# A change to a kernel

A Trainium2 kernel in raw Bass. Each change is traced through the code before it is run; then its result is given, and at the end why.

## The inputs

From the reference program:

~~~python
D_MODEL = 1024
BATCH = 1
SEQ = 256
DEPTH = 2
HEAD_DIM = 64
A_HEADS = 8
A_KV = 2
B_HEADS = 8
B_KV = 2
C_HEADS = 4
C_KV = 2
C_V_DIM = 2 * HEAD_DIM
WINDOW = 128
BLOCK = 128
GRID_W = 64
ROPE_THETA = 10000.0
NUM_BUCKETS = 32
MAX_DISTANCE = 128
N_BIAS_HEADS = B_HEADS + C_HEADS
D_FF = 2816
N_BRANCH = 3
BRANCH_WIDTH = 512
EPS = 1e-6
A_Q_W = A_HEADS * HEAD_DIM
A_KV_W = A_KV * HEAD_DIM
B_Q_W = B_HEADS * HEAD_DIM
B_KV_W = B_KV * HEAD_DIM
C_Q_W = C_HEADS * 2 * HEAD_DIM
C_K_W = C_KV * 2 * HEAD_DIM
C_V_W = C_KV * C_V_DIM
IN_SIZES = (A_Q_W, A_KV_W, A_KV_W, B_Q_W, B_KV_W, B_KV_W, C_Q_W, C_K_W, C_V_W, N_BRANCH * D_MODEL)
IN_COLS = sum(IN_SIZES)
CTX_LEN = 256
N_MIXERS = 2
N_FNET_LAYERS = (DEPTH + 1) // 2
N_RWKV_LAYERS = DEPTH // 2
N_VRES_LAYERS = N_RWKV_LAYERS - 1
FNET_GROUPS = 4
FNET_GROUP_DIM = D_MODEL // FNET_GROUPS
HEAD_SIZE = 64
N_HEADS = D_MODEL // HEAD_SIZE
D_DECAY_LORA = 64
D_AAA_LORA = 64
D_MV_LORA = 32
D_GATE_LORA = 128
N_DIRS = 2
def setup_inputs(seed=0):
    out = dict(first_inputs(seed))
    for name, value in second_inputs(seed + 1).items():
        if name != "x":
            out[name + "_2"] = value
    return out
def setup_inputs(seed=0):
    import zlib
    import numpy as np
    out = dict(_drawn_inputs(seed))
    spreads = {}
    factors = {'norm_ffn1': 3.62,
     'qnorm_a': 8.0,
     'knorm_a': 8.0,
     'sink_b': 33.778,
     'subln_c': 12.517,
     'norm_ffn2': 4.301,
     'ada_b_2': 4.118,
     'fnet_bo_2': 8.0,
     'rw_w1_2': 4.464,
     'rw_w2_2': 3.807,
     'rw_lnx_w_2': 3.604,
     'rw_lnx_b_2': 39.504}
    for name, (base, spread) in spreads.items():
        noise = np.random.default_rng([zlib.crc32(name.encode()), seed]).standard_normal(out[name].shape)
        drawn = base * np.exp(spread * noise) if base else spread * noise
        out[name] = __import__('jax').numpy.asarray(drawn.astype(out[name].dtype))
    for name, factor in factors.items():
        out[name] = (out[name] * factor).astype(out[name].dtype)
    return out
~~~

## The kernel

This version passes the check below. Parts that the changes do not touch are left out, as marked.

~~~python
import math
from contextlib import ExitStack
import numpy as np
import concourse.bass as bass
from concourse import mybir
F32 = mybir.dt.float32
F32R = mybir.dt.float32r
ALU = mybir.AluOpType
ACT = mybir.ActivationFunctionType
AX = mybir.AxisListType
P = 128
D = 1024
KT = D // P
SEQ = 256
TT = SEQ // P
# ... lines 16 to 23 left out
NE = 16
# ... lines 25 to 44 left out
        self.sem = sem
        self.count = 0
    def up(self):
        self.count += 1
        return self.sem, 1
# ... lines 50 to 55 left out
class Early:
# ... lines 57 to 63 left out
        self.mod = self.mod_all.rearrange("p (g c) -> p g c", g=3)
# ... lines 65 to 72 left out
    def wait(self, eng, name, n):
        eng.wait_ge(self.p.early[name].sem, n)
    def up(self, name):
        return self.p.early[name].up()
    def on_act(self, act, n):
        p = self.p
        if n == 0:
# ... lines 80 to 83 left out
            act.dma_start(self.gain, p.io["norm_final"].to_broadcast([P, D])).then_inc(*p.params_loaded.dma())
# ... lines 85 to 123 left out
    def on_dve(self, dve, n):
# ... lines 125 to 132 left out
        elif n in (4, 5):
            for g in ((0, 1), (2,))[n - 4]:
                self.wait(dve, "mod_turned", g + 1)
                p.copy_mod(dve, g, 6 + g % 2).then_inc(*self.up("mod_copied"))
# ... lines 137 to 146 left out
class Program:
    def __init__(self, nc, io, ctx):
# ... lines 149 to 156 left out
        self.ident = sb("ident", P)
        self.small = sb("small", 1024)
        self.second_mod = sb("second_modulation", 3 * NB)
        self.last = ctx.enter_context(ExitStack())
# ... lines 161 to 171 left out
        self.psum = ctx.enter_context(nc.psum_tensor("banks", [P, 8, NB], F32))
# ... lines 173 to 187 left out
        self.turned = signal("transposed_in_psum")
        self.turn_saved = signal("transposed_saved")
        self.saved = signal("bank_saved")
        self.rounded = signal("half_chunk_rounded")
        self.rest = signal("half_chunk_rest")
        self.first_half_used = signal("first_half_used")
        self.stored = signal("stored")
        self.wkv = []
        self.moe = {n: signal("moe_" + n) for n in (
            "projected row_turned normed featured logits gathered aff_ready aff_turned gate_rows gate_saved pos_ready "
# ... lines 198 to 203 stand in the diff
        self.kept_loaded = [signal(f"kept_loaded{i}") for i in range(3)]
        self.rowed = signal("row_ready")
        self.row_squared = signal("row_squared")
        self.row_meant = signal("row_mean_ready")
        self.row_rooted = signal("row_root_ready")
# ... lines 209 to 231 left out
        self.moe |= {"offset_summed": self.qk_turned, "offset_saved": self.qk_saved}
# ... lines 233 to 244 left out
    def so_far(self):
        signals = (*self.wkv, *self.moe.values(), *list(self.early.values())[:6], self.rowed, self.rounded, self.rest, self.first_half_used, self.ve, self.se, self.te,
                   self.ge, self.act_done, self.hid_done, self.turned, self.turn_saved, self.saved, self.scored,
                   self.attended, self.gated, self.chunks_used, self.params_loaded, self.consts_loaded)
        return [(s.sem, s.count) for s in signals if s.count]
    def meet(self, eng, before=None):
        waited = self.waited.setdefault(eng, {})
        for sem, count in self.so_far() if before is None else before:
            if waited.get(sem, 0) < count:
                eng.wait_ge(sem, count)
                waited[sem] = count
    def tiles(self, off, a, b):
        return self.arena[:, off:off + a * b].rearrange("p (a b) -> p a b", a=a)
    def bank(self, b, n=1):
        return self.psum[:, b:b + n, :]
# ... lines 260 to 264 left out
    def stream_weights(self):
        stream = self.io["stream"]
        @self.block.sync
        def _(sp):
# ... lines 269 to 271 left out
            with sp.Fori(1, self.chunk // RING) as turn:
                for s in range(RING):
                    sp.wait_ge(self.chunks_used.sem, turn * RING + (s + 1 - RING))
                    sp.dma_start(self.slot(s), stream[turn * RING + s]).then_inc(self.slot_loaded[s], 16)
# ... lines 276 to 307 left out
    def to_features(self, xn, hT, n_tiles, scale, shift=None):
        nc = self.nc
        groups = [(t, h) for t in range(n_tiles) for h in range(2)]
        normed, turned, saved = self.ve.count, self.turned.count, self.turn_saved.count
        @self.block.tensor
        def _(pe):
            self.meet(pe)
            pe.wait_ge(self.ve.sem, normed)
            for g, (t, h) in enumerate(groups):
                if g >= 8:
                    pe.wait_ge(self.turn_saved.sem, saved + g - 7)
# ... lines 319 to 322 left out
                last.then_inc(*self.turned.up())
        @self.block.vector
        def _(dve):
            for g, (t, h) in enumerate(groups):
                dve.wait_ge(self.turned.sem, turned + g + 1)
# ... lines 328 to 330 left out
                if shift is None:
                    ins.then_inc(*self.turn_saved.up())
                else:
                    ins.then_inc(*self.ve.up())
                    dve.wait_ge(self.ve.sem, self.ve.count)
                    nc.vector.tensor_tensor(out, out, bc(shift(t)[:, 4 * h:4 * h + 4], P), ALU.add)\
                        .then_inc(*self.turn_saved.up())
    def turn_plain(self, src_of, dst_of, n_groups, first_bank=0, n_banks=8):
        nc = self.nc
        before = (self.ve.count, self.se.count, self.ge.count)
        turned, saved = self.turned.count, self.turn_saved.count
        @self.block.tensor
        def _(pe):
            for s, n in zip((self.ve, self.se, self.ge), before):
                pe.wait_ge(s.sem, n)
            for g in range(n_groups):
                if g >= n_banks:
                    pe.wait_ge(self.turn_saved.sem, saved + g - n_banks + 1)
# ... lines 349 to 354 left out
                last.then_inc(*self.turned.up())
        @self.block.vector
        def _(dve):
            for g in range(n_groups):
                dve.wait_ge(self.turned.sem, turned + g + 1)
# ... lines 360 to 363 left out
                nc.vector.tensor_copy(dst, src).then_inc(*self.turn_saved.up())
    def project(self, lhs, n_chunks, token_tiles, banks, ready):
        nc, c0 = self.nc, self.chunk
        @self.block.tensor
        def _(pe):
            ready(pe)
            for c in range(n_chunks):
                self.wait_chunk(pe, c0 + c)
                w = self.slot(c0 + c)
                for t in token_tiles:
                    for j in range(2):
                        k = 2 * c + j
                        for half in range(2):
                            last = nc.tensor.matmul(
                                self.psum[:, banks(t) + half, :], lhs(k, t),
                                w[:, j * D + half * NB:j * D + (half + 1) * NB],
                                start=(k == 0), stop=(k == 2 * n_chunks - 1))
                last.then_inc(*self.chunks_used.up())
        self.chunk += n_chunks
# ... lines 383 to 406 left out
    def seam(self, params, n):
# ... lines 408 to 414 left out
        def wait(eng, signal, n):
            eng.wait_ge(signal.sem, base[signal] + n)
# ... lines 417 to 420 left out
        def turned(t, h):
            return self.psum[:, 4 + 2 * t + h, :].rearrange("p (k c) -> p k c", k=4)
        def on_act(act, round_half):
            def square(t):
                if finish is None:
                    act.wait_ge(self.consts_loaded.sem, consts)
                else:
                    wait(act, self.rowed, t + 1)
# ... lines 429 to 432 left out
            def high(t):
                for h in range(2):
                    wait(act, self.features, 2 * t + h + 1)
                    act.copy(part(self.h_hi, t, h), turned(t, h)).then_inc(*self.parts_high.up())
# ... lines 437 to 476 left out
        def turn(pe, t):
            wait(pe, self.row_normed, t + 1)
            for h in range(2):
                for j in range(4):
                    k = 4 * h + j
                    last = pe.transpose(self.psum[:, 4 + 2 * t + h, j * P:(j + 1) * P], xn[:, t, k * P:(k + 1) * P], self.ident[:, :])
                last.then_inc(*self.features.up())
        return on_act, on_dve, turn
    def ffn(self, stage, second, ada=None, inner=None):
# ... lines 486 to 517 left out
        def round_half(act, i):
# ... lines 519 to 523 left out
            act.copy(split[i % 4][0], source(i)).then_inc(*self.rounded.up())
# ... lines 525 to 557 left out
        def _(pe):
            def turn(n):
                pe.wait_ge(self.hid_done.sem, hid0 + n + 1)
                if n >= 2:
                    pe.wait_ge(self.hid_split.sem, ve0 + n - 1)
                for f in range(2):
                    for t in range(TT):
                        at = (f * TT + t) * P
                        last = nc.tensor.transpose(self.psum[:, 4 + n % 2, at:at + P],
                                                   hid[:, n % 2, t, f * P:(f + 1) * P], self.ident[:, :])
                last.then_inc(*self.turned.up())
            def up(n, i, t):
                hi, lo = split[i % 4]
                for j in range(2):
                    k = 2 * (i % 4) + j
                    at = k * SEQ + t * P
                    last = product(pe, self.psum[:, (n % 2) * 2 + t, :], h_hi[:, at:at + P], h_lo[:, at:at + P],
                                   hi[:, j * NB:(j + 1) * NB], lo[:, j * NB:(j + 1) * NB], k == 0, k == KT - 1)
                return last
# ... lines 577 to 681 left out
        def _(act):
            def save(n):
                act.wait_ge(self.turned.sem, turned0 + n + 1)
                nc.scalar.copy(hid_hi[:, 2 * n:2 * n + 2, :],
                               self.psum[:, 4 + n % 2, :].rearrange("p (a b) -> p a b", a=2))\
                    .then_inc(*self.turn_saved.up())
# ... lines 688 to 711 left out
        def _(dve):
            def save(n):
                dve.wait_ge(self.turn_saved.sem, tsave0 + n + 1)
                out = hid_lo[:, 2 * n:2 * n + 2, :]
                nc.vector.tensor_tensor(out, self.psum[:, 4 + n % 2, :].rearrange("p (a b) -> p a b", a=2),
                                        hid_hi[:, 2 * n:2 * n + 2, :].bitcast(F32), ALU.subtract).then_inc(*self.hid_split.up())
# ... lines 718 to 734 left out
            for i in range(UP + 4, N):
                rest_half(dve, i)
                if i == N - 2:
                    dve.wait_ge(self.added_up.sem, added0 + 1)
                    saved = self.second_mod[:, group * NB:(group + 1) * NB]
# ... lines 740 to 810 left out
    def mixer(self, layer, stage):
# ... lines 812 to 815 left out
        A = self.arena
# ... lines 817 to 844 left out
        def wait(eng, signal, n):
            eng.wait_ge(signal.sem, base[signal] + n)
# ... lines 847 to 1191 left out
        def _(dve):
# ... lines 1193 to 1244 left out
            def outputs(ph):
# ... lines 1246 to 1260 left out
                if branch == "C":
# ... lines 1262 to 1265 left out
                    dve.tensor_tensor(first, self.psum[:, 6, :].rearrange("p (h c) -> p h c", c=P), bc(rden[:, 0:4], P),
                                      ALU.mult).then_inc(*self.saved.up())
                    dve.wait_ge(ve.sem, ve.count)
                    dve.wait_ge(self.saved.sem, self.saved.count)
                    dve.tensor_tensor(out, out, tmp_c[:, t, :], ALU.add).then_inc(*ve.up())
                else:
                    dve.tensor_tensor(out.rearrange("p (h c) -> p h c", c=HD),
                                      self.psum[:, 7, :].rearrange("p (h c) -> p h c", c=HD), bc(rden, HD), ALU.mult)\
                        .then_inc(*self.saved.up())
# ... lines 1275 to 1333 left out
        def finish(dve, t):
# ... lines 1335 to 1338 left out
            last.then_inc(*self.rowed.up())
# ... lines 1340 to 1345 left out
        def _(pool):
# ... lines 1347 to 1352 left out
            for n in range(2):
# ... lines 1354 to 1356 left out
                for part in range(4):
                    o, mine = 16 * (part ^ 1), 16 * part
                    pool.tensor_tensor(turns[n][:, :, 1, mine:mine + 16], rope[:, :, 1, mine:mine + 16],
                                       g[:, o:o + 16].unsqueeze(1).to_broadcast([P, TT, 16]), ALU.mult).then_inc(*self.ge.up())
# ... lines 1361 to 1381 left out
    MOD = 34064
# ... lines 1383 to 1388 left out
    def copy_mod(self, dve, g, bank):
        src = self.psum[:, bank, :].rearrange("p (b a h r) -> p a h b r", b=4, a=2, h=2)
        for a in range(2):
            for s in range(2):
                last = dve.tensor_copy(self.modcol[:, 2 * g + a, s, :].rearrange("p (h b) -> p h b", h=2), src[:, a, :, :, s])
        return last
# ... lines 1395 to 1400 left out
    def fourier(self):
        nc, io, ve = self.nc, self.io, self.ve
        early = self.early_stage
        A = self.arena
# ... lines 1405 to 1413 left out
        gate = [A[:, 14336 + D * s:14336 + D * (s + 1)] for s in range(2)]
        mod = self.tiles(self.MOD, 3, NB)
# ... lines 1416 to 1426 left out
        def wait(eng, signal, n):
            eng.wait_ge(signal.sem, base[signal] + n)
# ... lines 1429 to 1431 left out
        def _(pe):
            def turn(t):
                wait(pe, self.row_normed, t + 1)
                for k in range(KT):
                    last = pe.transpose(self.psum[:, 2 * t + k // 4, (k % 4) * P:(k % 4 + 1) * P], xn[:, t, k * P:(k + 1) * P],
                                        self.ident[:, :])
                last.then_inc(*self.features.up())
            pe.wait_ge(self.early["ctx_featured"].sem, TT)
            pe.wait_ge(self.params_loaded.sem, early.params)
            for i, (t, g) in enumerate(first):
# ... lines 1442 to 1446 left out
                if i >= 4:
                    wait(pe, self.saved, i - 3)
# ... lines 1449 to 1458 left out
            for i, (s, g) in enumerate(second):
                if i == 0:
                    wait(pe, self.saved, len(first))
                    pe.wait_ge(self.early["gate_saved"].sem, 1)
# ... lines 1463 to 1467 left out
                if i == 4:
                    pe.wait_ge(self.early["gate_saved"].sem, 2)
                if i >= 6:
                    wait(pe, self.saved, len(first) + 2 * (i - 5))
# ... lines 1472 to 1477 left out
        def _(act):
            def square(t, n):
                if n == 0:
                    wait(act, self.rowed, t + 1)
# ... lines 1482 to 1493 left out
            def save(i):
                t, g = first[i]
                wait(act, self.te, i + 1)
                act.copy(mixed[:, t, g, :], self.psum[:, 4 + i % 4, 0:WAVES]).then_inc(*self.saved.up())
# ... lines 1498 to 1510 left out
            act.dma_start(b_o, io["fnet_bo"].to_broadcast([P, D])).then_inc(*self.params_loaded.dma())
# ... lines 1512 to 1515 left out
            for i, (s, g) in enumerate(second):
                wait(act, self.te, 16 + i + 1 + i // 4 + 1)
                for half, waves in ((1, slice(SEQ, 0, -1)), (0, slice(0, SEQ))):
                    act.copy(fT[:, 2 * g + half, s * SEQ:(s + 1) * SEQ], self.psum[:, unit_bank[i], waves]).then_inc(*self.saved.up())
        all_saved = self.saved.count
        @self.block.vector
        def _(dve):
# ... lines 1523 to 1540 left out
            def middle(i):
                s, g = second[i]
                wait(dve, self.saved, 16 + 2 * i + 1)
# ... lines 1544 to 1563 left out
            for s in range(2):
                wait(dve, self.features, 2 + s + 1)
                dve.tensor_copy(gate[s].rearrange("p (a b) -> p a b", a=2), self.bank(2 * s, 2)).then_inc(*self.early["gate_saved"].up())
# ... lines 1567 to 1570 left out
        def ready(pe, t):
            if t == 0:
                pe.wait_ge(self.saved.sem, all_saved)
                pe.wait_ge(self.parts_low.sem, all_low)
        return lambda k, t: fT[:, k, t * P:(t + 1) * P], ready, lambda t: gate[t // 2], b_o
    def experts(self, layer, lhs, ready, mix_gate, mix_bias, turn_next=None, between=None):
        nc, io = self.nc, self.io
        S = 2 if layer == 0 else 1
# ... lines 1579 to 1581 left out
        W = D // Q
        A = self.arena
# ... lines 1584 to 1598 left out
        mod = self.tiles(self.MOD, 3, NB)
        gate = mod[:, 2, 0:W]
# ... lines 1601 to 1603 left out
        scaled = st[:, 208:208 + S * KT * NE].rearrange("p (s k e) -> p s k e", s=S, k=KT) if S == 1 else \
# ... lines 1605 to 1616 left out
        before = self.so_far()
        def wait(eng, name, n):
            eng.wait_ge(self.moe[name].sem, base[name] + n)
        def up(name):
            return self.moe[name].up()
# ... lines 1622 to 1642 left out
        def halves(ap):
            return ap.rearrange("p (a b) -> p a b", a=2)
        @self.block.tensor
        def _(pe):
            def project(t, behind={}):
                ready(pe, t)
                for c in range(4):
                    if c - 1 in behind:
                        behind[c - 1]()
                    if t == 0:
                        self.wait_chunk(pe, c0 + c)
                    w = self.slot(c0 + c)
                    for j in range(2):
                        k = 2 * c + j
                        for half in range(2):
                            last = pe.matmul(self.psum[:, 2 * t + half, :], lhs(k, t),
                                             w[:, j * D + half * NB:j * D + (half + 1) * NB], start=(k == 0), stop=(k == KT - 1))
                    if t == n_t - 1:
                        last.then_inc(*self.chunks_used.up())
                if t < n_t - 1:
                    last.then_inc(*up("projected"))
            def turn_row(t):
                wait(pe, "rowed", t + 1)
                for k in range(KT):
                    last = pe.transpose(self.psum[:, 2 * t + k // 4, (k % 4) * P:(k % 4 + 1) * P],
                                        row(t)[:, k * P:(k + 1) * P], self.ident[:, :])
                last.then_inc(*up("row_turned"))
            def logits(t):
                if t == 0:
                    wait(pe, "scaled", 1)
                wait(pe, "featured", t + 1)
                for k in range(KT):
                    last = pe.matmul(self.psum[:, 0, t * NE:(t + 1) * NE], hT[:, k, t * P:(t + 1) * P], scaled[:, t // TT, k, :],
# ... lines 1676 to 1678 left out
            def offset_sums():
                wait(pe, "scaled", 1)
# ... lines 1681 to 1684 left out
            def offset_rows():
                wait(pe, "offset_saved", 1)
                for s in range(S):
                    pe.matmul(self.psum[:, offset_bank, (n_t + s) * NE:(n_t + s + 1) * NE], self.ident[0:S, s:s + 1].to_broadcast([S, P]),
                              offset_sum, start=True, stop=True)
            def spread(e):
                return table[:, e, :] if S == 2 else self.ident[0:SE, e:e + 1].to_broadcast([SE, P])
            def keep_warm(bank, n):
                for _ in range(n):
                    pe.matmul(self.psum[:, bank, :], self.ident[:, :], row(0)[:, 0:NB], start=True, stop=True)
            def gate_rows():
                for q in range(Q):
                    half, first = q * W // NB, q * W % NB
                    for s in range(S):
                        r, place = 32 * (2 + half) + s, (q * S + s) * CAP
                        last = pe.matmul(self.psum[place:place + CAP, HID, 0:W], self.ident[:, r:r + 1].to_broadcast([P, CAP]),
                                         mod[:, 2, first:first + W], start=True, stop=True)
                last.then_inc(*up("gate_rows"))
# ... lines 1703 to 1713 left out
            def sum_expert(e, t, bank, begin=0):
                for q in range(Q):
                    for s in range(S):
                        r = (q * S + s) * CAP
                        if S == 2:
                            out, first = self.psum[:, bank + 2 * s + q, 0:W], e == begin
                        else:
                            out, first = self.psum[:, bank + q, t * W:(t + 1) * W], e == 0 and t == 0
# ... lines 1722 to 1728 stand in the diff
                project(3, {0: lambda: turn_row(2), 1: lambda: logits(1), 2: offset_sums})
                logits(2)
                offset_rows()
            else:
                project(1, {1: lambda: turn_row(0), 2: offset_sums})
# ... lines 1734 to 1740 left out
            wait(pe, "aff_ready", 1)
            for t in range(TT):
                last = pe.transpose(self.psum[0:SE, 1, t * P:(t + 1) * P], aff[:, t].rearrange("p s e -> p (s e)"), self.ident[:, :])
            last.then_inc(*up("aff_turned"))
            gate_rows()
            keep_warm(7, 4 if S == 1 else 2)
            wait(pe, "pos_ready", 1)
            for t in range(TT):
                last = pe.transpose(self.psum[:, 1, 256 + t * SE:256 + (t + 1) * SE], pos[:, t * P:(t + 1) * P],
                                    self.ident[0:SE, 0:SE])
            last.then_inc(*up("pos_turned"))
            keep_warm(7, 1)
            wait(pe, "gate_saved", 1)
            for m in range(4):
                gather(0, m, 4 + m)
            for e in range(NE):
# ... lines 1757 to 1759 left out
                for c in range(12):
# ... lines 1761 to 1765 left out
                    if c == 4 and e:
                        wait(pe, "weighted", e)
                        wait(pe, "ys", e)
                        if S == 2:
# ... lines 1770 to 1773 left out
                            else:
                                if e == EARLY + 1:
                                    wait(pe, "pos_ready", 2)
# ... lines 1777 to 1781 left out
                    if c == 8:
# ... lines 1783 to 1786 left out
                        for j in range(W // P):
                            last = pe.transpose(self.psum[:, HID, j * P:(j + 1) * P], hid[:, e % 2, j * P:(j + 1) * P],
                                                self.ident[:, :])
# ... lines 1790 to 1831 left out
        def _(act):
            for t, (s, _) in enumerate(tile_of):
                wait(act, "rowed", t + 1)
# ... lines 1835 to 1847 left out
            wait(act, "gate_rows", 1)
            act.copy(gate, self.psum[:, HID, 0:W]).then_inc(*up("gate_saved"))
# ... lines 1850 to 1859 left out
            if after_ranks:
                wait(act, "pos_ready", 1)
# ... lines 1862 to 1865 left out
            for e in range(NE):
# ... lines 1867 to 1869 left out
                if e == 12 and layer:
                    act.dma_start(gain, io["final_g"].to_broadcast([P, D])).then_inc(*self.kept_loaded[2].dma())
                act.activation(silu[:, e % 2, 0:W], self.psum[:, GATE, 0:W], ACT.Silu).then_inc(*up("silu"))
                wait(act, "hid_turned", e + 1)
                act.copy(hidT[:, e % 2, 0:W], self.psum[:, HID, 0:W]).then_inc(*up("hid_saved"))
                if e < 12:
                    save_gathered(e // 4 + 1, e % 4, GATE)
            act.activation(self.small[:, 16:17], self.ident[:, 0:1], ACT.Sqrt).then_inc(*self.se.up())
            if S == 1:
                for t in range(TT):
                    act.wait_ge(self.rowed.sem, norm0[self.rowed] + t + 1)
# ... lines 1881 to 1885 left out
        def _(dve):
# ... lines 1887 to 1898 left out
            last.then_inc(*up("scaled"))
            for t in range(n_t):
# ... lines 1901 to 1907 left out
                dve.tensor_tensor(row(t), row(t), tmp[:, t % 2, :], ALU.add).then_inc(*up("rowed"))
# ... lines 1909 to 1924 left out
            dve.tensor_tensor(aff, aff, bc(by_tile[2], NE), ALU.mult).then_inc(*up("aff_ready"))
            wait(dve, "aff_turned", 1)
# ... lines 1927 to 1933 left out
            dve.tensor_tensor(pos, pos, mask, ALU.mult).then_inc(*up("pos_ready"))
# ... lines 1935 to 1950 left out
            for e in range(NE):
# ... lines 1952 to 1961 left out
                if e == 0:
                    wait(dve, "gate_saved", 1)
                dve.tensor_tensor(ys[:, e, :], self.psum[:, DOWN, 0:W], gate, ALU.mult).then_inc(*up("ys"))
# ... lines 1965 to 1968 left out
            if S == 1:
                def finish(t):
                    wait(dve, "summed", TT)
                    by_block = row(t).rearrange("p (q d) -> p q d", q=Q)
                    dve.tensor_tensor(by_block, by_block, self.psum[:, SUM:SUM + Q, t * W:(t + 1) * W], ALU.add).then_inc(*self.rowed.up())
# ... lines 1974 to 1995 left out
    def kept_places(self, layer):
        def whole(*places):
            return [[self.arena[:, o:o + CHUNK]] for o in places]
        def halves(*places):
            return [[self.arena[:, o:o + D] for o in places]]
# ... lines 2001 to 2018 left out
    def load_start(self):
        io, nc = self.io, self.nc
        @self.block.sync
        def _(sp):
# ... lines 2023 to 2025 left out
            sp.dma_start(self.ident[:, :], io["ident"]).then_inc(*self.consts_loaded.dma())
            sp.dma_start(self.ada[:, 256:512], io["c_cols"]).then_inc(*self.consts_loaded.dma())
    def row_norms(self):
# ... lines 2029 to 2032 left out
        def wait(eng, signal, n):
            eng.wait_ge(signal.sem, base[signal] + n)
        def row(t):
            return self.resid[:, t * D:(t + 1) * D]
        def square(act, n):
            t = order[n]
            wait(act, self.rowed, n + 1)
# ... lines 2040 to 2056 left out
        def rows_ready(eng, n):
            wait(eng, self.rowed, n)
        return xn, square, root, mean, norm, normed, rows_ready
    def rwkv_inputs(self, norms):
        nc, io, ve, se = self.nc, self.io, self.ve, self.se
        n_t, T4 = 4, 4 * P
        A = self.arena
# ... lines 2064 to 2071 left out
        self.halves = A[:, 16192:16194]
# ... lines 2073 to 2082 left out
        mod = self.tiles(self.MOD, 3, NB)
# ... lines 2084 to 2092 left out
        def wait(eng, signal, n):
            eng.wait_ge(signal.sem, base[signal] + n)
        mods = self.moe
        mod0 = {n: mods[n].count for n in ("aff_ready", "aff_turned", "pos_ready", "less_max", "selected", "pos_turned", "hid")}
        bias_loaded = self.kept_loaded[2].count
        def mod_wait(eng, name, n):
            eng.wait_ge(mods[name].sem, mod0[name] + n)
        @self.block.tensor
        def _(pe):
            def turn_mod(g, bank, n):
                mod_wait(pe, "aff_ready", n)
                for b in range(4):
                    last = pe.transpose(self.psum[:, bank, b * P:(b + 1) * P], mod[:, g, b * P:(b + 1) * P], self.ident[:, :])
                last.then_inc(*mods["aff_turned"].up())
            def turn(t, bank):
                normed(pe, t)
                for h in range(2):
                    for j in range(4):
                        k = 4 * h + j
                        last = pe.transpose(self.psum[:, bank + h, j * P:(j + 1) * P], xn[:, t, k * P:(k + 1) * P], self.ident[:, :])
                last.then_inc(*self.features.up())
# ... lines 2114 to 2121 left out
            def project(c0, src, tl, place, saved):
                for c in range(4):
                    mod_wait(pe, "selected", place + c + 1)
                    self.wait_chunk(pe, c0 + c)
                    w = self.slot(c0 + c)
                    for t in tl:
                        if c == 0 and saved is not None:
                            saved(t)
                        for j in range(2):
                            k = 2 * c + j
                            for half in range(2):
                                last = pe.matmul(self.psum[:, 2 * t + half, :], src[:, k, t * P:(t + 1) * P],
                                                 w[:, j * D + half * NB:j * D + (half + 1) * NB], start=(k == 0), stop=(k == KT - 1))
                        if c == 3 and t != tl[-1]:
                            last.then_inc(*self.tile_done.up())
                    last.then_inc(*self.chunks_used.up())
            def free_for_k(t):
                if t < 2:
                    wait(pe, self.saved, t + 1)
                elif t == 2:
                    mod_wait(pe, "hid", 2)
                else:
                    mod_wait(pe, "hid", 3)
                    mod_wait(pe, "pos_ready", 2)
# ... lines 2146 to 2151 left out
            mod_wait(pe, "pos_ready", 1)
            turn(3, 4)
            project(r0, first, range(2), 0, lambda t: wait(pe, self.parts_high, t + 2))
# ... lines 2155 to 2163 left out
        def values(pe, t, c):
# ... lines 2165 to 2167 left out
            if c == 0:
                wait(pe, self.saved, (5, 6, 7, 8)[t])
# ... lines 2170 to 2179 left out
        def save_values(act, t):
# ... lines 2181 to 2184 left out
            act.copy(self.v[:, t, :].rearrange("p (a b) -> p a b", a=2), self.bank(4 + 2 * (t % 2), 2)).then_inc(*self.saved.up())
        def values_saved(pe, n):
            wait(pe, self.saved, 6 + n)
        @self.block.scalar
        def _(act):
# ... lines 2190 to 2196 left out
            def evacuate(dst, t, done):
                act.wait_ge(*done)
                act.copy(dst[:, t, :].rearrange("p (a b) -> p a b", a=2), self.bank(2 * t, 2)).then_inc(*self.saved.up())
            def hidden(dst, bank, func, n):
                wait(act, self.te, n)
                act.activation(dst, self.psum[:, bank, 0:dst.shape[1]], func).then_inc(*mods["hid"].up())
# ... lines 2203 to 2219 left out
            act.dma_start(kk_row, io["k_k"].to_broadcast([P, D])).then_inc(*self.params_loaded.dma())
# ... lines 2221 to 2226 left out
        def _(dve):
# ... lines 2228 to 2232 left out
                dve.tensor_tensor(mod[:, g, :], self.second_mod[:, g * NB:(g + 1) * NB], bias, ALU.add).then_inc(*mods["aff_ready"].up())
# ... lines 2234 to 2236 left out
                dve.wait_ge(mods["pos_ready"].sem, mods["pos_ready"].count)
# ... lines 2238 to 2312 left out
            for t in range(n_t):
                wait(dve, self.saved, 2 + t + 1)
# ... lines 2315 to 2319 left out
            dve.tensor_scalar(ss, ss, 1e-12, None, ALU.add).then_inc(*mods["pos_turned"].up())
# ... lines 2321 to 2325 left out
    def rwkv_scan(self, values, save_values, values_saved):
        nc, io = self.nc, self.io
        A, ident = self.arena, self.ident
        CS = -math.exp(-0.5)
        before = self.so_far()
# ... lines 2331 to 2344 left out
        th_w, th_a, Pinv, Pex, kd, KT = (take(U) for _ in range(6))
# ... lines 2346 to 2351 left out
        W = take(U)
# ... lines 2353 to 2357 left out
        S = tiles(take(3 * HD), 3)
# ... lines 2359 to 2424 left out
        def _(pe):
# ... lines 2426 to 2452 left out
            def turn(u, b):
                if b == 0:
                    pe.wait_ge(rt_ready.sem, u + 1)
                    if u < units - 1:
                        pe.wait_ge(pc_ready.sem, u + 2)
                    else:
                        pe.wait_ge(lr_masked.sem, u)
                        pe.wait_ge(lakv_saved.sem, u)
                elif b == 2 and u < units - 1:
                    pe.wait_ge(sums_excl.sem, u + 2)
                src, made, done = ((At, at_ready, turned_a), (Bt, bt_ready, turned_b), (Kt, kt_ready, turned_k))[b]
                pe.wait_ge(made.sem, u + 1)
                for t in range(4):
                    last = pe.transpose(self.psum[:, F[b], cols(t)], src[u % 3][:, cols(t)], ident[:, :])
                last.then_inc(*done.up())
# ... lines 2468 to 2582 left out
            def step(u, s):
                t, c = order[u % 2][s]
                if s == 1:
                    pe.wait_ge(mt_saved.sem, u + 1)
                pe.wait_ge(state_ready.sem, 7 * u + s)
                for h in range(2):
                    before_it = S[half(h), s - 1, :] if s < 4 else Sbd[half(h), s - 4, half(h)]
                    last = pe.matmul(self.psum[half(h), BB + c, blk(t)], MT[half(h), c, t, :], before_it, start=False, stop=False, skip_group_check=True)
                last.then_inc(*stepped.up())
# ... lines 2592 to 2598 left out
            def output_gates():
# ... lines 2600 to 2603 left out
                last.then_inc(*self.moe["logits"].up())
# ... lines 2605 to 2688 left out
        def _(dve):
# ... lines 2690 to 2791 left out
            def mean(t):
# ... lines 2793 to 2796 left out
                dve.tensor_tensor(y, y, bc(mu[t], HD), ALU.subtract).then_inc(*self.moe["meant"].up())
            def variance(t):
                dve.wait_ge(self.moe["squared"].sem, early0["squared"] + t + 1)
                then(dve.tensor_reduce(var[t], heads(early(squares, t)), AX.X, ALU.add))
                dve.tensor_scalar(var[t], var[t], 1.0 / HD, LNX_EPS, ALU.mult, ALU.add).then_inc(*self.moe["meant"].up())
            def scale(t):
                y = heads(early(self.r, t))
                dve.wait_ge(self.moe["rooted"].sem, early0["rooted"] + t + 1)
                then(dve.reciprocal(var[t], rs[t]))
                then(dve.tensor_tensor(y, y, bc(var[t], HD), ALU.mult))
            def add_rows(t):
                y = early(self.r, t)
                dve.wait_ge(self.params_loaded.sem, rows0 + 48)
                then(dve.tensor_tensor(y, y, ln_row[:, 0:done], ALU.mult))
                dve.wait_ge(self.ge.sem, bonus0 + 2 * t + 2)
                then(dve.tensor_tensor(y, y, early(output_bonus, t), ALU.add))
# ... lines 2813 to 2819 stand in the diff
            for s in range(units + 4):
                g, f, l, b, e = (u if 0 <= u < units else None for u in (s, s - 1, s - 2, s - 3, s - 4))
                if l is not None:
                    masks(l)
                if l is not None:
                    place(l, 1)
# ... lines 2826 to 2832 left out
                    add_offsets(g)
                if s == units + 2:
                    variance(0)
                    variance(1)
                    scale(0)
                if b is not None:
# ... lines 2839 to 2849 stand in the diff
                if l is not None:
                    place(l, 3)
                    turn_x(l, 4)
                if g is not None:
                    exclude(g)
# ... lines 2855 to 2872 left out
        def _(act):
            def load_rows(i):
# ... lines 2875 to 2877 left out
                act.dma_start(prow[i % 2].rearrange("p n c -> p (n c)"), io["pair_rows"][i:i + 1, :].to_broadcast([P, 7 * P]))\
                    .then_inc(*rows_loaded[i % 2].dma())
            def copy(dst, src, ready, value, done):
                act.wait_ge(ready.sem, value)
                act.copy(dst, src).then_inc(*done.up())
# ... lines 2883 to 2922 left out
            def save_z(u, n):
                copy(Z, self.psum[:, LB:LB + 2, 0:P], z_ready, 5 * u + n, z_saved)
# ... lines 2925 to 2947 left out
            for s in range(2, units + 3):
# ... lines 2949 to 2951 left out
                if b is not None:
# ... lines 2953 to 2955 left out
                    act.copy(GW[half(1), 1], tiles(self.psum[half(0), BB + 1, :])).then_inc(*gw_saved.up())
                if s == units + 2:
                    for t in range(TT):
                        act.wait_ge(self.moe["meant"].sem, early0["meant"] + t + 1)
                        act.activation(squares[:, t, 0:done], self.r[:, t, 0:done], ACT.Square).then_inc(*self.moe["squared"].up())
                    for t in range(TT):
                        act.wait_ge(self.moe["meant"].sem, early0["meant"] + TT + t + 1)
                        act.activation(rs[t], var[t], ACT.Sqrt).then_inc(*self.moe["rooted"].up())
# ... lines 2964 to 3095 left out
        self.wkv = [y_saved, bonus_added]
    def rwkv_output(self):
        nc, io, ve, se = self.nc, self.io, self.ve, self.se
        y, out = self.r, self.tiles(6144, TT, D)
        oT = self.tiles(18432, KT, SEQ)
        ln = self.norm_rows_of_output
        bonus, squares = self.tiles(2048, TT, D), self.tiles(4096, TT, D)
        gate = self.arena[:, 28864:29888]
        mod = self.tiles(self.MOD, 3, NB)
        last_heads, last = slice(D // HD - 2, D // HD), slice(D - P, D)
        mu, var, rs = (x[:, :, last_heads] for x in self.output_norm)
        before = self.so_far()
        mods = self.moe
        names = ("aff_ready", "aff_turned", "pos_ready", "gate_rows", "gate_saved", "rooted", "squared", "meant", "rowed",
# ... lines 3110 to 3115 stand in the diff
            return mods[name].up()
        def heads(ap):
# ... lines 3118 to 3149 stand in the diff
            wait(act, "meant", 1)
            act.activation(squares[:, :, last], y[:, :, last], ACT.Square).then_inc(*up("squared"))
            for i in early[2:4]:
# ... lines 3153 to 3165 stand in the diff
                ins.then_inc(*ve.up())
                dve.wait_ge(ve.sem, ve.count)
            self.meet(dve, before)
            yl = y[:, :, last]
            then(dve.tensor_reduce(mu, heads(yl), AX.X, ALU.add))
            then(dve.tensor_scalar(mu, mu, 1.0 / HD, None, ALU.mult))
            dve.tensor_tensor(heads(yl), heads(yl), mu.unsqueeze(3).to_broadcast([P, TT, 2, HD]), ALU.subtract).then_inc(*up("meant"))
# ... lines 3173 to 3175 left out
            wait(dve, "rooted", 1)
            then(dve.reciprocal(var, rs))
            then(dve.tensor_tensor(heads(yl), heads(yl), var.unsqueeze(3).to_broadcast([P, TT, 2, HD]), ALU.mult))
            then(dve.tensor_tensor(yl, yl, ln[:, 0, last].unsqueeze(1).to_broadcast([P, TT, P]), ALU.mult))
            then(dve.tensor_tensor(yl, yl, bonus[:, :, last], ALU.add))
# ... lines 3181 to 3190 stand in the diff
        self.stream_weights()
        @self.block.sync
        def _(sp):
            for t in range(TT):
                self.outputs(sp, t)
# ... lines 3196 to 3234 left out
def _mixer(w_in, w_branch, w_out):
    w_in = w_in.copy()
# ... lines 3237 to 3240 left out
    last = w_out.reshape(2, 4, P, 2, NB).transpose(0, 3, 2, 1, 4).reshape(-1, P, CHUNK)
# ... lines 3242 to 3247 left out
    def up(w, group):
        for n, chunk in enumerate(_gate_up(w)):
            parts.append(chunk[None])
            if n % 2 == 0 and 2 <= n < 2 + 2 * KT:
                parts.append(ada[group][n // 2 - 1:n // 2])
# ... lines 3253 to 3344 left out
    for before in (s, HD - 1 - s):
# ... lines 3346 to 3367 left out
~~~

## The check

Each version is built for the chip and then run in the instruction-level simulator with its race detector on. The run must end, and the outputs must be finite and agree with the reference within bounds. A version can fail by a data race, a semaphore race, a deadlock, NaN or inf, wrong values, a read of memory that it has not written, or a refusal by the build. The simulator fills memory that was never written with NaN and refuses most reads of bytes that still belong to an earlier tile.

## Change 1, to the kernel above

~~~diff
--- before.py
+++ after.py
@@ -198,6 +198,7 @@
             "pos_turned selected scaled xs_saved silu weighted hid hid_turned hid_saved ys spread summed rowed squared meant rooted "
             "less_max expd").split()}
         self.weighted, self.added_up = self.moe["weighted"], self.moe["summed"]
+        self.heads_gated = self.moe["scaled"]
         self.early = {n: signal("early_" + n) for n in "conditioned mod_added mod_turned mod_copied mod_ready mod_moved".split()}
         self.early |= {"ctx_" + n: self.moe[n] for n in ("squared", "meant", "rooted", "normed", "featured")}
         self.early |= {"ctx_turned": self.moe["row_turned"], "gate_saved": self.moe["gate_saved"], "row_finished": self.moe["rowed"]}
@@ -1722,7 +1723,7 @@
                         last = pe.matmul(out, selT[r:r + CAP, e, t * P:(t + 1) * P], ys[r:r + CAP, e, :], start=first, stop=False,
                                          skip_group_check=True)
                 return last
-            project(0, {} if turn_next is None else {2: lambda: turn_next(pe)})
+            project(0, {c: lambda step=step: step(pe) for c, step in (turn_next or {}).items()})
             if S == 2:
                 project(1, {1: lambda: turn_row(0)})
                 project(2, {1: lambda: turn_row(1), 2: lambda: logits(0)})
@@ -2813,7 +2814,7 @@
             def gate(t):
                 dve.wait_ge(self.moe["logits"].sem, early0["logits"] + 1)
                 dve.tensor_tensor(early(gated, t), early(self.r, t), self.bank(1 + 2 * t, 2).rearrange("p a b -> p (a b)")[:, 0:done],
-                                  ALU.mult)
+                                  ALU.mult).then_inc(*self.heads_gated.up())
             def modulate():
                 dve.tensor_tensor(self.tiles(self.MOD, 3, NB)[:, 1, :], self.second_mod[:, NB:2 * NB], modulation_bias, ALU.add)\
                     .then_inc(*self.moe["aff_ready"].up())
@@ -2839,11 +2840,11 @@
                     save_mt(b)
                     save_ht(b)
                 if s == units + 2:
+                    add_rows(0)
+                    gate(0)
                     scale(1)
-                    for t in range(TT):
-                        add_rows(t)
-                    for t in range(TT):
-                        gate(t)
+                    add_rows(1)
+                    gate(1)
                     modulate()
                 if g is not None:
                     keys(g)
@@ -3110,6 +3111,8 @@
                  "logits")
         base = {n: mods[n].count for n in names}
         turned, saved = self.turned.count, self.turn_saved.count
+        heads_gated0 = self.heads_gated.count - TT
+        head_banks = (5, 6), (7, 3)
         def wait(eng, name, n):
             eng.wait_ge(mods[name].sem, base[name] + n)
         def up(name):
@@ -3118,32 +3121,41 @@
             return ap.rearrange("p t (h c) -> p t h c", c=HD)
         def halves(ap):
             return ap.rearrange("p (a b) -> p a b", a=2)
-        def turn(pe, t):
-            wait(pe, "rowed", t + 1)
-            for k in range(KT):
-                ins = pe.transpose(self.psum[:, 6 + k // 4, (k % 4) * P:(k % 4 + 1) * P], out[:, t, k * P:(k + 1) * P], self.ident[:, :])
+        def turn_heads(pe, t):
+            pe.wait_ge(self.heads_gated.sem, heads_gated0 + t + 1)
+            if t == 1:
+                pe.wait_ge(self.wkv[0].sem, self.wkv[0].count)
+            for k in range(KT - 1):
+                ins = pe.transpose(self.psum[:, head_banks[t][k // 4], (k % 4) * P:(k % 4 + 1) * P], out[:, t, k * P:(k + 1) * P],
+                                   self.ident[:, :])
             ins.then_inc(*self.turned.up())
+        def turn_last(pe):
+            wait(pe, "rowed", TT)
+            pe.wait_ge(self.turn_saved.sem, saved + 2)
+            for t in range(TT):
+                ins = pe.transpose(self.psum[:, 7, t * P:(t + 1) * P], out[:, t, last], self.ident[:, :])
+            ins.then_inc(*self.turned.up())
+            wait(pe, "aff_ready", 0)
+            for h in range(2):
+                ins = pe.matmul(self.psum[:, 5 + h, :], self.ident[:, 32 * h:32 * h + 1].to_broadcast([P, P]), mod[:, 1, :],
+                                 start=True, stop=True)
+            ins.then_inc(*up("gate_rows"))
+            for b in range(4):
+                ins = pe.transpose(self.psum[:, 4, b * P:(b + 1) * P], mod[:, 1, b * P:(b + 1) * P], self.ident[:, :])
+            ins.then_inc(*up("aff_turned"))
         @self.block.tensor
         def _(pe):
-            self.meet(pe, before)
-            wait(pe, "aff_ready", 0)
-            for b in range(4):
-                ins = pe.transpose(self.psum[:, 5, b * P:(b + 1) * P], mod[:, 1, b * P:(b + 1) * P], self.ident[:, :])
-            ins.then_inc(*up("aff_turned"))
-            for h in range(2):
-                ins = pe.matmul(self.psum[:, 6 + h, :], self.ident[:, 32 * h:32 * h + 1].to_broadcast([P, P]), mod[:, 1, :],
-                                 start=True, stop=True)
-            ins.then_inc(*up("gate_rows"))
-            wait(pe, "gate_saved", 1)
-            turn(pe, 0)
+            turn_heads(pe, 0)
         @self.block.scalar
         def _(act):
+            def save_heads(t):
+                act.wait_ge(self.turned.sem, turned + t + 1)
+                for bank, n in zip(head_banks[t], (4, KT - 5)):
+                    k = 0 if n == 4 else 4
+                    ins = act.copy(oT[:, k:k + n, t * P:(t + 1) * P], self.psum[:, bank, 0:n * P].rearrange("p (a b) -> p a b", a=n))
+                ins.then_inc(*self.turn_saved.up())
+            save_heads(0)
             self.meet(act, before)
-            def save(t):
-                act.wait_ge(self.turned.sem, turned + t + 1)
-                for h in range(2):
-                    ins = act.copy(oT[:, 4 * h:4 * h + 4, t * P:(t + 1) * P], self.psum[:, 6 + h, :].rearrange("p (a b) -> p a b", a=4))
-                ins.then_inc(*self.turn_saved.up())
             early = self.kept_loads(1)[0]
             for i in early[0:2]:
                 self.load_kept(act, 1, i, 0)
@@ -3153,13 +3165,14 @@
                 self.load_kept(act, 1, i, 0)
             wait(act, "meant", 2)
             act.activation(rs, var, ACT.Sqrt).then_inc(*up("rooted"))
+            save_heads(1)
+            act.wait_ge(self.turned.sem, turned + 3)
+            act.copy(oT[:, KT - 1, :], self.psum[:, 7, 0:SEQ]).then_inc(*self.turn_saved.up())
             wait(act, "gate_rows", 1)
-            act.copy(halves(gate), self.bank(6, 2)).then_inc(*up("gate_saved"))
+            act.copy(halves(gate), self.bank(5, 2)).then_inc(*up("gate_saved"))
             self.load_routing(act, 1)
             for i in early[4:]:
                 self.load_kept(act, 1, i, 0)
-            save(0)
-            save(1)
         @self.block.vector
         def _(dve):
             def then(ins):
@@ -3181,10 +3194,12 @@
             for t in range(TT):
                 dve.tensor_tensor(out[:, t, last], y[:, t, last], self.psum[:, 2 + 2 * t, NB - P:NB], ALU.mult).then_inc(*up("rowed"))
             wait(dve, "aff_turned", 1)
-            self.copy_mod(dve, 1, 5).then_inc(*up("pos_ready"))
+            self.copy_mod(dve, 1, 4).then_inc(*up("pos_ready"))
         def ready(pe, t):
-            pe.wait_ge(self.turn_saved.sem, saved + t + 1)
-        return lambda k, t: oT[:, k, t * P:(t + 1) * P], ready, lambda t: gate, None, lambda pe: turn(pe, 1)
+            pe.wait_ge(self.turn_saved.sem, saved + (1 if t == 0 else 3))
+        def last_ready(pe):
+            pe.wait_ge(self.turn_saved.sem, saved + 3)
+        return lambda k, t: oT[:, k, t * P:(t + 1) * P], ready, lambda t: gate, None, {0: lambda pe: turn_heads(pe, 1), 1: turn_last, 2: last_ready}
     def store(self):
         io, nc = self.io, self.nc
         out = self.tiles(0, TT, D)
~~~

### Trace

1. The diff, hunk by hunk.
 - Program init: `heads_gated` becomes an alias of `moe["scaled"]`.
 - `experts`, tensor side: `project(0, …)` takes a dict of steps, keyed by chunk, instead of one callable at key 2.
 - Scan `gate(t)`: the DVE product now increments `heads_gated`.
 - Scan at `s == units + 2`: order becomes add_rows(0), gate(0), scale(1), add_rows(1), gate(1), modulate.
 - `rwkv_output` head: `heads_gated0 = count - TT`, `head_banks = (5, 6), (7, 3)`.
 - PE side: `self.meet(pe, before)` and the wait on `gate_saved` go; `turn_heads` (banks 5,6 then 7,3) and `turn_last` (bank 7, gate rows in 5,6, modulation in 4) arrive. Only `turn_heads(pe, 0)` is issued in this block.
 - ACT side: `save_heads(0)` before the meet, `save_heads(1)` after the Sqrt, a copy of block 7, gate copied from banks 5,6.
 - DVE: `copy_mod` from bank 4. The return hands `experts` the dict {0, 1, 2}.

2. Does the gate reorder keep its inputs? `scale(0)` is issued earlier in the same step under `variance(1)`, and `then(...)` presumably waits on `ve`; add_rows(0) follows scale(0), gate(0) follows add_rows(0). Each tile keeps scale, add, gate in order. `rooted` for tile 1 depends on `variance(1)`, issued before, so no cycle forms.

3. Is `heads_gated0` right? Two increments come from gate(0) and gate(1), so the count less TT=2 is the value before them, if no other user of "scaled" falls between; none is printed. In the second expert stage, "scaled" is incremented only later, by the same engine.

4. Does the dict land where intended? In `project`, `if c - 1 in behind` runs key 0 before c=1, key 1 before c=2, key 2 before c=3. With t=0: c=0 reads k=0,1; c=1 k=2,3; c=2 k=4,5; c=3 k=6,7. `ready(0)` waits for saved+1, which covers k 0..6; `last_ready` waits for saved+3, which covers k=7. `lambda step=step` binds each step, so late binding is no issue. `fourier` returns four values, so `turn_next` is None there and `(turn_next or {})` serves.

5. Banks. gate(0) reads banks 1,2 and gate(1) 3,4. The late DVE product reads `self.psum[:, 2 + 2 * t, NB - P:NB]`, banks 2 and 4. turn_heads(0) writes 5,6; project(0) writes 0,1 after gate(0); turn_heads(1) writes 7 and 3 after `heads_gated0 + 2`, when gate(1) has finished with bank 3. turn_last writes bank 7 after saved+2, banks 5,6 after the same wait (ACT has read them), and bank 4 after `rowed` reaches TT, so the DVE read of bank 4 is over. project(1) writes 2,3 after saved+3, later than `rowed` 2 and the save of bank 3. Which banks the scan's last unit still uses stands in left-out lines; the wait on `self.wkv[0]` covers its saved output for t==1 only.

6. ACT order against PE: save_heads(0) needs turned+1; the squares and Sqrt need DVE; save_heads(1) needs turned+2, issued by PE before c=1; the copy needs turned+3, after `rowed`, which needs `rooted`, issued by ACT before save_heads(1). No cycle. `act.copy(oT[:, KT - 1, :], …0:SEQ)` is 256 columns to 256, matching two transposes.

7. Is `gate` still ordered before its reader? Formerly PE waited on `gate_saved`. Now ACT copies it after saved+3 while PE may finish project(0). The count of `gate_saved` is raised while `rwkv_output` is built, so `before = self.so_far()` in `experts` holds it; whether DVE meets that list is in left-out lines. Not decided here.

8. When are the counts of `turn_last` taken? The blocks are traced at once: `all_saved = self.saved.count` after the ACT block in `fourier` relies on it. But `turn_last` runs only when `experts` traces its own PE block. So `ins.then_inc(*up("gate_rows"))` and `ins.then_inc(*up("aff_turned"))` raise these counters inside `experts`. The former deferred callable raised only `turned`.

9. What do the waits in `experts` expect? Its helper is `eng.wait_ge(self.moe[name].sem, base[name] + n)`, and `up` uses the same `self.moe[name]`. The line that sets `base` is left out, but it must exist before the PE block, since that block's first helpers use it, and every printed sibling takes counts at entry. Let X be the count of "aff_turned" at entry. turn_last makes X+1, and the expert stage's own transposes into bank 1 make X+2. In `rwkv_output`, DVE waits for X+1 before `copy_mod`, correctly.

10. Then in `experts` DVE runs `.then_inc(*up("aff_ready"))` followed by `wait(dve, "aff_turned", 1)`, that is X+1, already met by turn_last. DVE goes on to the affinity rows. PE has only then begun `wait(pe, "aff_ready", 1)` and `pe.transpose(self.psum[0:SE, 1, t * P:(t + 1) * P], …)`. The evident consumer of that wait is the transposed affinity in bank 1. Nothing orders the DVE read after the PE write. By the Trainium skill's PSUM page, a TensorE write and a VectorE access to one bank and quadrant together are a collision, and semaphores must guard them.

11. The same slip on "gate_rows": ACT's `wait(act, "gate_rows", 1)` in `experts` is met by turn_last's increment, so `act.copy(gate, self.psum[:, HID, 0:W])` no longer waits for the expert stage's `gate_rows()` matmuls into HID. That is a second unordered pair, printed on both sides.

12. Could it be a semaphore race instead? Both increments of each semaphore come from PE, in order, and the threshold X+1 is met by the first on every schedule. The wait is definite, only too early. No clear is involved.

13. Could it be a deadlock? The waits are too low, never too high, so nothing blocks. Unwritten memory is less likely: bank 1 was written by project(0) and turn_row before, so stale bytes would be finite.

14. Weighing: certain on the printed waits are the early `gate_rows` copy from HID and the early passage of "aff_turned"; the gate ordering of step 7 is only possible. Wrong values would follow too, but the race detector should meet the unordered PSUM access first. The remaining doubt is the left-out definition of `base`. The forecast is a data race between PE writes and DVE or ACT reads of PSUM in the second expert stage.

Verdict before the run: it fails with a data race (chance of passing: 10 in 100).

### Result

The version failed with a data race.

~~~text
PsumBankConflict: PSUM bank conflict (core 0): PE WRITE(banks) and the earlier DVE READ(banks) both use PSUM bank 1, partitions 0-31, and nothing orders them: the earlier instruction is DVE instruction #1729 and engine PE is only synchronized with DVE instructions through #1728.
Prior Instruction I-25165 : DVE TensorCopy wait:S[moe_aff_turned]>=4 out=[dt.float32@scratch7_0_set+27840:[[35600, 16], [1, 256]]] in=[dt.float32@banks_set+512:[[4096, 16], [1, 256]]]  update:S[vector_steps]++1
Current Instruction I-22849 :  PE Matmult wait:S[moe_aff_ready]>=5 out=[dt.float32@banks_set+512:[[4096, 16], [1, 128]]] in=[dt.float32@ident_set:[[128, 128], [1, 128]], dt.float32@small_set+152:[[1024, 128], [1, 16]]] start_tensor_calc=True stop_tensor_calc=True is_transpose=True tile_size=(128, 32) tile_position=(0, 0) 
~~~

## Trying a fix

Steps 8 to 10 found it: DVE #1729 passes `moe_aff_turned` >= 4 on `turn_last`'s increment and reads bank 1 before PE's `aff` transpose, itself behind `moe_aff_ready` >= 5. Step 11's `gate_rows` slips likewise. Both counts must rise before `experts` takes its bases, so `rwkv_output` should reserve them.

~~~diff
--- before.py
+++ after.py
@@ -3114,4 +3114,5 @@
         heads_gated0 = self.heads_gated.count - TT
         head_banks = (5, 6), (7, 3)
+        gate_rows_done, mod_turned_done = mods["gate_rows"].up(), mods["aff_turned"].up()
         def wait(eng, name, n):
             eng.wait_ge(mods[name].sem, base[name] + n)
@@ -3140,8 +3141,8 @@
                 ins = pe.matmul(self.psum[:, 5 + h, :], self.ident[:, 32 * h:32 * h + 1].to_broadcast([P, P]), mod[:, 1, :],
                                  start=True, stop=True)
-            ins.then_inc(*up("gate_rows"))
+            ins.then_inc(*gate_rows_done)
             for b in range(4):
                 ins = pe.transpose(self.psum[:, 4, b * P:(b + 1) * P], mod[:, 1, b * P:(b + 1) * P], self.ident[:, :])
-            ins.then_inc(*up("aff_turned"))
+            ins.then_inc(*mod_turned_done)
         @self.block.tensor
         def _(pe):
~~~

The instructions still raise each semaphore once, but `experts` should now start its bases one higher and wait for its own transposes and gate rows. An engine that meets `before` gains no new dependence, since the counts of `gate_saved` and `pos_ready` already there depend on `turn_last`; the printed PE block starts without a meet. The remaining risk is a bank reuse or ordering fault later in the expert stage that this early stop hid. Chance of passing: 84 in 100.

The patched version passed the check.

The run confirms that counting both increments in `rwkv_output` removes the reported conflict and that the deferred steps still run to the end; the patched version was not run on a chip. It cures the fault, adds no `wait_ge` line to the code and gives up no part of the change. The `gate_rows` half was not tested alone. That `experts` takes its bases at entry, as the cause and the forecast assume, rests on a left-out line.

## Why change 1 failed

The deciding rule is in the code: a count raised while a later stage is traced is absent from the base that this stage took on entry, so its wait for one more is met by the earlier stage's increment. That the base is taken on entry stands in no printed line, but the runs bear it out. The conflict rule comes from the message and the PSUM page.

Before the change both increments stood in `rwkv_output`'s own tensor block and were counted before `experts` was traced.

A chip would be harmed: the early copy can read what bank 1 held before the affinity transposes, and an overlap is a `PSUM_COLLISION`.

The trace in hindsight. Steps 8 to 10 decided it, and they hold.

Step 9 rested on the left-out line that sets `base`, and step 10 on the left-out DVE read; the message's wait and its bank 1 operand bear both out. The early copy out of HID in step 11 has the same cause; the patched version removes it with its reserved `gate_rows` count. As a separate failure it was not run. The bank and `gate` doubts of steps 5 and 7 are not reported in the patched version's run.

To carry over. When increments move from a stage's own block into a function that a later stage traces, check when that later stage takes its base counts, and whether each moved semaphore is also waited on there by number.
